# A change to a kernel

A Trainium2 kernel in Tile. Each change is traced through the code before it is run; then its result is given, and at the end why.

## The inputs

From the reference program:

~~~python
D_MODEL = 1024
BATCH = 1
SEQ = 128
DEPTH = 2
DEC_BATCH = 1
DEC_SEQ = 1024
PAST_LEN = 128
GRID_W = 64
EPS = 1e-6
D_CONV = 512
CONV_K = 31
NA_HEADS = 8
HEAD_DIM = 64
D_ATT = NA_HEADS * HEAD_DIM
NA_ROWS = 8
NA_COLS = 16
NA_QCB = 16
NA_KCB = NA_QCB + NA_COLS
ATT_SCALE = HEAD_DIM ** -0.5
Q_BLOCK = 128
D_IN_EVEN = 3 * D_CONV + 4 * D_ATT
SPLITS_EVEN = (D_CONV, 2 * D_CONV, 3 * D_CONV, 3 * D_CONV + D_ATT, 3 * D_CONV + 2 * D_ATT, 3 * D_CONV + 3 * D_ATT)
D_POOL = D_MODEL
POOL_WINDOWS = (2, 4, 8, 16)
POOL_GROUPS = 4
POOL_GD = D_POOL // POOL_GROUPS
kernel_name = 'hybrid_conv_natten_pool_diffusion_step'
_drawn_inputs = setup_inputs
def setup_inputs(seed: int = 0) -> dict:
    key = jax.random.key(seed)
    ks = jax.random.split(key, 32)
    def nrm(k, shape, s):
        return jax.random.normal(k, shape, jnp.float32) * s
    d = D_MODEL
    return {
        'x_prompt': nrm(ks[0], (BATCH, SEQ, d), 1.0),
        'x_sample': nrm(ks[1], (DEC_BATCH, DEC_SEQ, d), 1.0),
        'cache_k_0': nrm(ks[2], (DEC_BATCH, PAST_LEN, NA_HEADS, HEAD_DIM), 1.0),
        'cache_v_0': nrm(ks[3], (DEC_BATCH, PAST_LEN, NA_HEADS, HEAD_DIM), 1.0),
        'c': nrm(ks[4], (DEC_BATCH, d), 1.0),
        'c_ctx': nrm(ks[5], (d,), 1.0),
        'norm_g_0': 1.0 + nrm(ks[6], (d,), 0.02),
        'w_ada_0': nrm(ks[7], (d, 3 * d), 0.5 * d ** -0.5),
        'b_ada_0': nrm(ks[8], (3 * d,), 0.02),
        'w_in_0': nrm(ks[9], (d, D_IN_EVEN), d ** -0.5),
        'conv_w_0': nrm(ks[10], (CONV_K, D_CONV), CONV_K ** -0.5),
        'conv_b_0': nrm(ks[11], (D_CONV,), 0.01),
        'conv_ln_g_0': 1.0 + nrm(ks[12], (D_CONV,), 0.02),
        'conv_ln_b_0': nrm(ks[13], (D_CONV,), 0.01),
        'q_norm_0': 1.0 + nrm(ks[14], (HEAD_DIM,), 0.02),
        'k_norm_0': 1.0 + nrm(ks[15], (HEAD_DIM,), 0.02),
        'rpb_0': nrm(ks[16], (NA_HEADS, 2 * NA_ROWS - 1, 2 * NA_COLS - 1), 0.1),
        'w_out_0': nrm(ks[17], (D_CONV + D_ATT, d), (D_CONV + D_ATT) ** -0.5),
        'norm_g_1': 1.0 + nrm(ks[18], (d,), 0.02),
        'w_ada_1': nrm(ks[19], (d, 3 * d), 0.5 * d ** -0.5),
        'b_ada_1': nrm(ks[20], (3 * d,), 0.02),
        'w_in_1': nrm(ks[21], (d, 2 * D_POOL), d ** -0.5),
        'pool_w_1': nrm(ks[22], (POOL_GROUPS, POOL_GD, POOL_GD), POOL_GD ** -0.5),
        'pool_scale_1': 1.0 + nrm(ks[23], (D_POOL,), 0.02),
        'w_out_1': nrm(ks[24], (D_POOL, d), D_POOL ** -0.5),
    }
def setup_inputs(seed=0):
    import zlib
    import numpy as np
    out = dict(_drawn_inputs(seed))
    spreads = {}
    factors = {'cache_k_0': 7.048,
     'cache_v_0': 5.5,
     'norm_g_0': 2.836,
     'conv_b_0': 8.0,
     'conv_ln_g_0': 8.0,
     'conv_ln_b_0': 38.186,
     'q_norm_0': 8.0,
     'k_norm_0': 3.024,
     'rpb_0': 200.0,
     'norm_g_1': 8.0,
     'b_ada_1': 4.28,
     'pool_scale_1': 68.002}
    for name, (base, spread) in spreads.items():
        noise = np.random.default_rng([zlib.crc32(name.encode()), seed]).standard_normal(out[name].shape)
        drawn = base * np.exp(spread * noise) if base else spread * noise
        out[name] = jnp.asarray(drawn.astype(out[name].dtype))
    for name, factor in factors.items():
        out[name] = (out[name] * factor).astype(out[name].dtype)
    return out
~~~

## The kernel

This version passes the check below. Parts that the changes do not touch are left out, as marked.

~~~python
from collections import deque
from contextlib import ExitStack
import numpy as np
import concourse.bass as bass
import concourse.tile as tile
from concourse import mybir
from concourse.masks import make_identity
F32 = mybir.dt.float32
F32R = mybir.dt.float32r
AF = mybir.ActivationFunctionType
ALU = mybir.AluOpType
AX = mybir.AxisListType
P = 128
EPS = 1e-6
NEG = -1e30
D = 1024
G = 384
SLOT = 1536
WUNIT = 1024
V_C, V_CC, V_NG, V_BA, V_CB, V_LG, V_LB, V_PS, V_QN, V_KN = 0, 8, (16, 48), (24, 56), 80, 84, 88, 92, 100, 101
CB = (0, 8, 24, 32)
JT = (0, 1, 1, 2)
RS = ((0, 0, 0, 0, 0, 1, 2, 3), (4, 5, 6, 7, 8, 8, 8, 8))
DR0 = ((7, 6, 5, 4, 3, 3, 3, 3), (3, 3, 3, 3, 3, 2, 1, 0))
def body(tc, A, O):
    nc = tc.nc
    with ExitStack() as ctx:
        const = ctx.enter_context(tc.tile_pool(name="const", bufs=1))
        wp = ctx.enter_context(tc.tile_pool(name="wp", bufs=2))
        arena = ctx.enter_context(tc.tile_pool(name="arena", bufs=1))
        tmpp = ctx.enter_context(tc.tile_pool(name="tmpp", bufs=5))
        smp = ctx.enter_context(tc.tile_pool(name="smp", bufs=8))
        psp = ctx.enter_context(tc.tile_pool(name="psp", bufs=1, space=bass.MemoryType.PSUM))
        _body(tc, nc, A, O, const, wp, arena, tmpp, smp, psp)
def _body(tc, nc, A, O, const, wp, arena, tmpp, smp, psp):
    ve, se, gp, te, sy = nc.vector, nc.scalar, nc.gpsimd, nc.tensor, nc.sync
    uid = [0]
    def nm(s):
        uid[0] += 1
        return f"{s}_{uid[0]}"
    def slot(i, dtype=F32, name="s"):
        return arena.tile([P, SLOT], dtype, tag=f"S{i}", bufs=1, name=nm(name))
    def bank(tag):
        return psp.tile([P, 512], F32, tag=tag, bufs={"mm": 4, "tp": 2, "cv": 2}[tag], name=nm(tag))
    def tmp(name="t"):
        return tmpp.tile([P, 512], F32, tag="t", name=nm(name))
    def small(n=16, name="sm"):
        t = smp.tile([P, 16], F32, tag="sm", name=nm(name))
        return t[:, :n]
    def gr_tile(dtype=F32):
        return const.tile([P, 2048], dtype, tag="gr", name=nm("gr"))
    gr = gr_tile()
    def gtile(i):
        return gr[:, i * 512 : (i + 1) * 512]
    def f(ap):
        return ap.bitcast(F32)
    ident = const.tile([P, P], F32, name="ident")
    make_identity(nc, ident)
    mhalf = const.tile([P, 16], F32, name="mhalf")
    gp.memset(mhalf, -0.5)
    one = const.tile([P, 1], F32, name="one")
    gp.memset(one, 1.0)
    corr = {}
    for w in (2, 4, 8, 16):
        t = const.tile([P, w], F32, name=f"corr{w}")
# ... lines 66 to 71 left out
    for r0, src, n in (
        (V_C, A["c"][0], 8), (V_CC, A["c_ctx"], 8), (V_NG[0], A["norm_g_0"], 8), (V_BA[0], A["b_ada_0"], 24),
    ):
        (se if r0 == V_CC else sy).dma_start(rows[r0 : r0 + n, :P], src.rearrange("(r p) -> r p", p=P))
    XS = (12, 13, 14, 15, 17, 19, 20, 12, 13)
    def x_src(t):
        return A["x_prompt"][0] if t == 8 else A["x_sample"][0, t * P : (t + 1) * P, :]
    xt = {}
    def load_x(t):
        xt[t] = slot(XS[t], name="x")[:, :D]
        last["x"] = sy.dma_start(xt[t], x_src(t)).ins
    def rstd_of(ss, n, scale, width=1):
        r = small(width, "rstd")
        gp.tensor_scalar(r, ss, scale, EPS, ALU.mult, ALU.add)
        gp.tensor_tensor(r, r, mhalf[:, :width], ALU.pow)
        return r
    normal = set()
    def norm_x(t):
        if t in normal:
            return
        normal.add(t)
        if t not in xt:
            load_x(t)
        ss = small(1, "ss")
        se.activation(slot(18, name="junk")[:, :D], xt[t], AF.Square, accum_out=ss)
        r = rstd_of(ss, D, 1.0 / D)
        ve.tensor_scalar(xt[t], xt[t], r, None, ALU.mult)
    last = {}
# ... lines 100 to 102 left out
    V = const.tile([P, NV], F32, name="V")
    vps = bank("tp")
    te.transpose(out=vps[:, :NV0], in_=rows[:NV0, :P], identity=ident[:NV0, :NV0])
# ... lines 106 to 110 left out
    sc = const.tile([P, 8, 2], F32, name="sc")
    ve.tensor_scalar(sc.rearrange("p k c -> p c k"), cu.rearrange("p (c k) -> p c k", c=2), 0.5, None, ALU.mult)
    vq = const.tile([P, 12], F32, name="vq")
    qn8, lgh, lbh = vq[:, 0:1], vq[:, 1:5], vq[:, 5:9]
    kn = V[:, V_KN : V_KN + 1]
    convw = const.tile([P, 4, 32], F32, name="convw")
    rows2, cwn = tmp("rows2"), tmp("cwn")
    knb = const.tile([P, 64], F32, name="knb")
    late = [
        (rows2[r0 - NV0 : r0 - NV0 + n, :P], src.rearrange("(r p) -> r p", p=P))
        for r0, src, n in (
            (V_CB, A["conv_b_0"], 4), (V_NG[1], A["norm_g_1"], 8), (V_BA[1], A["b_ada_1"], 24),
            (V_LG, A["conv_ln_g_0"], 4), (V_LB, A["conv_ln_b_0"], 4), (V_PS, A["pool_scale_1"], 8),
        )
    ]
    for r0, src in ((V_QN, A["q_norm_0"]), (V_KN, A["k_norm_0"])):
# ... lines 127 to 132 left out
    def late_vectors():
        ps = bank("tp")
        te.transpose(out=ps[:, : NV - NV0], in_=rows2[: NV - NV0, :P], identity=ident[: NV - NV0, : NV - NV0])
        ve.tensor_copy(V[:, NV0:], ps[:, : NV - NV0])
        ve.tensor_scalar(qn8, V[:, V_QN : V_QN + 1], 0.125, None, ALU.mult)
        ve.tensor_scalar(lgh, V[:, V_LG : V_LG + 4], 0.5, None, ALU.mult)
        ve.tensor_scalar(lbh, V[:, V_LB : V_LB + 4], 0.5, None, ALU.mult)
        ps = bank("tp")
        for c in range(4):
            te.transpose(out=ps[:, c * 32 : c * 32 + 31], in_=cwn[:31, c * P : (c + 1) * P], identity=ident[:31, :31])
        ve.tensor_scalar(convw[:, :, :31], ps[:, :P].rearrange("p (c k) -> p c k", c=4)[:, :, :31], 0.5, None, ALU.mult)
    def split(raw, n=WUNIT):
        hi = wp.tile([P, WUNIT], F32R, tag="whi", bufs=4, name=nm("whi"))
        lo = wp.tile([P, WUNIT], F32R, tag="wlo", bufs=4, name=nm("wlo"))
        se.copy(hi[:, :n], raw[:, :n])
        ve.tensor_tensor(lo[:, :n], raw[:, :n], f(hi[:, :n]), ALU.subtract)
        return hi.rearrange("p (k c) -> p k c", c=256), lo.rearrange("p (k c) -> p k c", c=256)
    W0_AT = {1: ((0, 0),), 2: ((0, 1), (1, 0)), 3: ((1, 1),)}
    def load_raw0(c, u):
        wi = A["w_in_0"]
        mem = slot((18, 20)[c], name="raw")[:, :WUNIT] if u else None
        return load_raw([wi[:, c * P : (c + 1) * P], wi[:, 512 + c * P : 512 + (c + 1) * P]], (4 * u,), mem)[0]
    def load_raw(srcs, at=None, mem=None):
        raws = []
        nk = srcs[0].shape[0] // P if srcs else 0
        for k0 in at or range(0, nk, 4):
            n = min(4, nk - k0)
            raw = mem if mem is not None else wp.tile([P, WUNIT], F32, tag="raw", bufs=2, name=nm("raw"))
# ... lines 161 to 170 left out
    def wsl(units, part, k, c0, n):
        return units[k // 4][part][:, k % 4, c0 : c0 + n]
    def hsl(hs, part, k, g, a=0, n=G):
        return hs[g][k // 4][part][:, k % 4, a : a + n]
    def chain_ws(out, units, c0, hs, g, nk=8, ks=None):
        for k in ks or range(nk):
            for i, (a, b) in enumerate(((0, 0), (0, 1), (1, 0))):
                te.matmul(out, wsl(units, a, k, c0, P), hsl(hs, b, k, g), start=(k == 0 and i == 0), stop=(k == nk - 1 and i == 2))
    def chain_tok(out, units, hs, t):
        g, a = t // 3, (t % 3) * P
        for k in range(8):
            for i, (p, q) in enumerate(((0, 0), (0, 1), (1, 0))):
                te.matmul(out, hsl(hs, p, k, g, a, P), wsl(units, q, k, 0, 256), start=(k == 0 and i == 0), stop=(k == 7 and i == 2))
    streams, owed = [], [0.0]
    def bg(ns):
        owed[0] += ns
        i = 0
        while owed[0] > 0 and i < len(streams):
            v = next(streams[i], 0)
            if v == 0:
                del streams[i]
            elif v is None:
                i += 1
            else:
                owed[0] -= v
        owed[0] = min(owed[0], 0.0)
    def bg_until(cond):
        while streams and not cond():
            if next(streams[0], 0) == 0:
                del streams[0]
    paq, pad_ = deque(), [0.0]
    def dma_later(dst, src):
        with tc.issue_after(last["x"]):
            last["d"] = sy.dma_start(dst, src)
    def pa(ns):
        pad_[0] += ns
        while paq and pad_[0] > 0:
            cost, fn = paq.popleft()
            fn()
            pad_[0] -= cost
        if not paq:
            pad_[0] = 0.0
    SH = [const.tile([P, 8, 2], F32, name=f"SH{l}") for l in range(2)]
    SC = [const.tile([P, 8, 2], F32, name=f"SC{l}") for l in range(2)]
    gsc = [tc.dram_tile([2, D], F32, name=f"gsc{l}") for l in range(2)]
    def fin_shift(l, dst, src, k0, n):
        b = V[:, V_BA[l] + k0 : V_BA[l] + k0 + n].unsqueeze(2).broadcast_to([P, n, 2])
        ve.tensor_tensor(dst[:, k0 : k0 + n, :], src, b, ALU.add)
    def fin_scale(l, dst, src, k0, n):
        b = V[:, V_BA[l] + 8 + k0 : V_BA[l] + 8 + k0 + n].unsqueeze(2).broadcast_to([P, n, 2])
        g = V[:, V_NG[l] + k0 : V_NG[l] + k0 + n].unsqueeze(2).broadcast_to([P, n, 2])
        ve.tensor_tensor(dst[:, k0 : k0 + n, :], src, b, ALU.add)
        ve.scalar_tensor_tensor(dst[:, k0 : k0 + n, :], dst[:, k0 : k0 + n, :], 1.0, g, ALU.add, ALU.mult)
    WAS = (0, 1, 2, 3, 4, 5, 6, 7, 8, 9, 10, 11, 16, 21, 22, 23)
    ads = [const.tile([P, P], F32, name=f"ads{i}") for i in range(2)]
# ... lines 226 to 229 left out
    X_AT = {3: (3,)}
# ... lines 231 to 236 left out
        for kh in range(2):
# ... lines 238 to 258 left out
        te.transpose(out=adt[:, :98], in_=t[:98, :], identity=ident[:98, :98])
# ... lines 260 to 265 left out
        def __init__(self, ids):
            self.ids, self.i, self.j = ids, 0, 0
            self.t = None
        def w(self):
            self.i += 1
            return slot(self.ids[self.i % 2], name="wad")[:, :D].rearrange("p (k c) -> p k c", c=256)
        def acc(self):
            if self.t is None:
                self.t = [slot(i, name="ada") for i in self.ids[2:]]
            self.j += 1
            return self.t[0][:, (self.j % 2) * 512 : (self.j % 2 + 1) * 512]
        def prod(self, k):
            return self.t[1][:, (k % 2) * 512 : (k % 2 + 1) * 512]
    class TmpMem(SlotMem):
        nk = 2
        def w(self):
            return tmp("wad").rearrange("p (k c) -> p k c", c=256)
        def acc(self):
            self.j += 1
            return gtile(2 + self.j % 2)
        def prod(self, k):
            return gtile(k % 2)
    def ada_block(l, col, fin, mem):
        src = A[f"w_ada_{l}"]
        st = {}
# ... lines 291 to 303 left out
        def end():
            fin(st["acc"])
# ... lines 306 to 310 left out
    def ada_last():
        paq.append((0.0, ada_end.pop()))
    def pa_drain():
        while paq:
            paq.popleft()[1]()
    def cols_fin(l, fin, dst, k0):
        def fn(acc):
            b = bank("tp")
            t = ads[k0 // 2 % 2]
            rows4 = [(32 * (2 * i + c), acc[:, c * 256 + i * P : c * 256 + (i + 1) * P]) for i in range(2) for c in range(2)]
            for r, a in rows4:
                te.matmul(b[r : r + 1, :P], one, a, start=True, stop=True, tile_position=(0, r))
            for r, _ in rows4:
                ve.tensor_copy(t[r : r + 1, :], b[r : r + 1, :P])
            o = bank("tp")
            te.transpose(out=o[:, :97], in_=t[:97, :], identity=ident[:97, :97])
            fin(l, dst, o[:, :P].rearrange("p (i c r) -> p i c r", i=2, c=2)[:, :, :, 0], k0, 2)
        return fn
    def gate_fin(l, q, n):
        def fn(accs):
            b, r, r2 = bank("tp"), tmp("gr"), tmp("gb")
            sy.dma_start(r2[:33, :n], A[f"b_ada_{l}"][2 * D + q * n : 2 * D + (q + 1) * n].unsqueeze(0).broadcast_to([33, n]))
            ve.tensor_scalar(r2[:33, :n], r2[:33, :n], 0.5, None, ALU.mult)
            for c in range(2):
                te.matmul(b[32 * c : 32 * c + 1, :n], one, accs[c], start=True, stop=True, tile_position=(0, 32 * c))
            for c in range(2):
                p = slice(32 * c, 32 * c + 1)
                ve.scalar_tensor_tensor(r[p, :n], b[p, :n], 0.5, r2[p, :n], ALU.mult, ALU.add)
                sy.dma_start(gsc[l][c : c + 1, q * n : (q + 1) * n], r[p, :n])
        return fn
    def halves_fin(fin):
        return lambda acc: fin([acc[:, c * 256 : (c + 1) * 256] for c in range(2)])
# ... lines 343 to 362 left out
    def load_gates(l):
        gt = {}
        for c in range(2):
            for hf in range(2):
                gt[c, hf] = gtile(2 * c + hf)
                sy.dma_start(gt[c, hf], gsc[l][c : c + 1, hf * 512 : (hf + 1) * 512].broadcast_to([P, 512]))
        return gt
    def make_h(g, src, l, hs, then=None):
        for k in range(8):
            if then and k % 2 == 0:
# ... lines 373 to 385 left out
    def hslots(ids):
        return [
            tuple(slot(i, F32R, "h").rearrange("p (k t) -> p k t", t=G) for i in ids[2 * kh : 2 * kh + 2]) for kh in range(2)
        ]
    h0 = {}
    def make_h0(g, then=None):
        for t in range(3 * g, 3 * g + 3):
            norm_x(t)
        h0[g] = hslots(range(4 * g, 4 * g + 4))
        make_h(g, [xt[t] for t in range(3 * g, 3 * g + 3)], 0, h0, then)
    vs = tc.dram_tile([D, 512], F32, name="vscr")
    y0d = tc.dram_tile([9 * P, D], F32, name="y0scr")
    VP = const.tile([P, 512], F32, name="VP")
    US = (21, 22, 23)
    UW = 1198
    PIECES = {0: ((0, G, 0),), 1: ((G, G, 0),), 2: ((2 * G, 256, 0), (1024 + 15, P, 256))}
    zc, za, qkn = {}, {}, {}
    ut = {}
    def silu2(ps, out, n=G):
        th = tmp("th")
        se.activation(th[:, :n], ps, AF.Tanh, scale=0.5)
        ve.scalar_tensor_tensor(out, th[:, :n], 1.0, ps, ALU.add, ALU.mult)
    NPTS = (4, 10, 13, 14)
# ... lines 409 to 415 left out
        pr = z if k == 0 else gr[:, 1200 + (k % 2) * 400 : 1200 + (k % 2) * 400 + G]
# ... lines 417 to 424 left out
    def tap(c, g, k):
        u = ut[c]
        if k == NPTS[c]:
            accs[c, g] = bank("cv")
        z = zc[g][:, c, :]
        for off, n, o in PIECES[g]:
            src = u[:, off + k : off + k + n]
            acc = accs[c, g][:, o : o + n]
            zp = z[:, o : o + n]
            ve.scalar_tensor_tensor(
                zp if k == 30 else acc, src, convw[:, c, k : k + 1], zp if k == NPTS[c] else acc, ALU.mult, ALU.add
            )
# ... lines 437 to 454 left out
    def ln_stream():
        for g in range(3):
            for v in layer_norm(g):
                yield v
            normed.append(g)
    def layer_norm(g):
        st, bs = {}, []
        def stats_in(i):
            b = bank("tp")
            for c in range(4):
                te.transpose(out=b[:, c * P : (c + 1) * P], in_=zc[g][:, c, i * P : (i + 1) * P], identity=ident)
            bs.append(b)
        def stats(i):
            b = bs.pop(0)
            s6, mv = small(6, "bn"), small(2, "mv")
            ve.bn_stats(s6, b)
            ve.bn_aggr(mv, s6)
            r = rstd_of(mv[:, 1:2], 1, 1.0)
            mr = small(1, "mr")
            ve.tensor_scalar(mr, mv[:, 0:1], r, -1.0, ALU.mult, ALU.mult)
            y = gtile(i)
            se.activation(y, b, AF.Identity, bias=mr, scale=r)
            st[i] = y
        def act_in(c):
            b = bank("tp")
            for i in range(3):
                te.transpose(out=b[:, i * P : (i + 1) * P], in_=st[i][:, c * P : (c + 1) * P], identity=ident)
            bs.append(b)
        def act(c):
            b = bs.pop(0)
            x2 = tmp("x2")
            se.activation(x2[:, :G], b[:, :G], AF.Identity, bias=lbh[:, c : c + 1], scale=lgh[:, c : c + 1])
            th = tmp("th")
            se.activation(th[:, :G], x2[:, :G], AF.Tanh)
            ve.scalar_tensor_tensor(zc[g][:, c, :], th[:, :G], 1.0, x2[:, :G], ALU.add, ALU.mult)
# ... lines 490 to 521 left out
                    def then(k):
                        for w, pa_, pb_ in bs:
                            chain_ws(pa_[:, :G], w, 0, h0, g, ks=(k,))
                            chain_ws(pb_[:, :G], w, P, h0, g, ks=(k,))
# ... lines 526 to 541 left out
    def p_v(vb):
# ... lines 543 to 561 left out
        return fn
    def qk_at(t, pr):
        return qkn[t // 3, pr // 2][:, t % 3, (pr % 2) * 256 : (pr % 2) * 256 + 256]
    def p_qk(pr):
# ... lines 566 to 602 left out
    def p_gb(blk):
        def fn(W):
            if blk == 0:
                bg_until(lambda: len(done) >= 3)
                streams.append(ln_stream())
            for s in range(2):
                for g in range(3):
                    if g not in za:
                        za[g] = slot(21 + g, name="za").rearrange("p (k t) -> p k t", t=G)
                    b = bank("mm")
                    chain_ws(b[:, :G], W, s * P, h0, g)
                    silu2(b[:, :G], za[g][:, 2 * blk + s, :])
# ... lines 615 to 617 left out
    def p_ga(W0, W1):
        for g in range(3):
            for i in range(4):
                b = bank("mm")
                chain_ws(b[:, :G], (W0, W1)[i // 2], (i % 2) * P, h0, g)
                bg(1500)
                bg_until(lambda: len(normed) > g)
                t2 = tmp("t2")
                silu2(b[:, :G], t2[:, :G])
                z = zc[g][:, i, :]
                ve.tensor_tensor(z, z, t2[:, :G], ALU.mult)
            attention_ahead(g)
    TB = tc.dram_tile([16, 3, 8, 15, 32], F32, name="tbias")
    def bias_table():
        t = slot(16, name="neg")
        gp.memset(t[:, :1440], NEG)
        dma_later(TB.rearrange("a b c d e -> (a b) (c d e)"), t[:, :1440])
        rp = A["rpb_0"]
        cs = 3 * 8 * 15 * 32
        def fill(jt, cq, n, w0, dw, i0, di):
            dst = bass.AP(TB.tensor, TB.offset + cq * cs + jt * 3840 + w0, [[32, 120], [cs + dw, n], [1, 16]])
            src = bass.AP(rp.tensor, rp.offset + i0, [[31, 120], [di, n], [1, 16]])
            sy.dma_start(dst, src)
        fill(0, 0, 8, 0, 0, 15, -1)
        fill(0, 8, 8, 0, 1, 7, 0)
# ... lines 643 to 645 left out
    EX = tc.dram_tile([8, 16, 3, 8, 256], F32, name="texp")
    def bias_windows():
        for m in range(8):
            sy.dma_start(
                EX[m].rearrange("q j h k -> (q j h) k"),
                TB[:, :, :, 7 - m : 15 - m, :].rearrange("q j h r w -> (q j h) (r w)"),
            )
    hold = {}
    BS = ((0, 1), (8, 9))
    VS = (6, 7)
    QS = ((2, 3), (10, 11), (2, 3), (10, 11))
    KS = ((4, 5), (12, 14), (4, 5), (12, 14))
    KL = 16
    bias = {}
    def bias_init(hf):
        for e in range(2):
            bias[hf, e] = slot(BS[hf][e], name="bias").rearrange("p (j k) -> p j k", k=512)
            win = bias[hf, e][:, :, 128:512] if hf == 0 else bias[hf, e][:, :, 0:384]
            cx = bias[hf, e][:, :, 0:128] if hf == 0 else bias[hf, e][:, :, 384:512]
            (gp if hf else ve).memset(win, NEG)
            (gp if hf else ve).memset(cx, 0.0)
    def bias_load(pr, hf):
        runs = ((0, 5), (5, 6), (6, 7), (7, 8)) if hf == 0 else ((0, 1), (1, 2), (2, 3), (3, 4), (4, 8))
        for e in range(2):
            h = 2 * pr + e
            for a, b in runs:
                off = 128 + RS[0][a] * 32 if hf == 0 else (RS[1][a] - 4) * 32
                m = 7 - DR0[hf][a]
                sy.dma_start(
                    bias[hf, e][a * 16 : b * 16, :, off : off + 256],
                    EX[m : m + b - a, :, :, h, :].rearrange("m q j k -> (m q) j k"),
                )
    vwd = tc.dram_tile([4, 5, P, 512], F32, name="vwin")
    def ctx_v():
        flat = A["cache_v_0"][0].rearrange("m h d -> m (h d)")
        s = flat.rearrange("(r w) c -> r w c", r=4)
        for j in range(4):
            rot = CB[j] % 32
            if rot == 0:
                dma_later(vwd[j, 4], flat)
            else:
                d = vwd[j, 4].rearrange("(r w) c -> r w c", r=4)
                dma_later(d[:, : 32 - rot, :], s[:, rot:, :])
                dma_later(d[:, 32 - rot :, :], s[:, :rot, :])
    def v_windows():
        for j in range(4):
            sy.dma_start(
                vwd[j, 0:4].rearrange("x (r w) c -> (x r) (w c)", r=4),
                vs.rearrange("(g w) c -> g w c", w=64)[:, CB[j] : CB[j] + 32, :].rearrange("g w c -> g (w c)"),
            )
    def v_load(pr):
        vw = {}
        for jj in range(2):
            t = slot(VS[jj], name="vw")[:, :1280].rearrange("p (x c) -> p x c", c=P)
            sy.dma_start(t, vwd[2 * jj : 2 * jj + 2, :, :, pr * P : (pr + 1) * P].rearrange("j x m c -> m (j x) c"))
            for j in range(2):
                vw[2 * jj + j] = [t[:, 5 * j + x, :] for x in range(5)]
        return vw
    qkT = {}
    H = (slice(0, 64), slice(64, 128))
    def prep(pr):
        qs = [slot(i, F32R, "q")[:, :D] for i in QS[pr]]
        qc = tmp("qc")
        qp, ck = qc[:, 0 : 2 * P], qc[:, 2 * P : 3 * P]
        last["ck"] = sy.dma_start(ck, A["cache_k_0"][0].rearrange("m h d -> m (h d)")[:, pr * P : (pr + 1) * P]).ins
        banks = []
        for t0 in (0, 4, 8):
            b = bank("mm")
            for t in range(t0, min(9, t0 + 4)):
                o = b[:, (t - t0) * P : (t - t0 + 1) * P]
                if t < 8:
                    r = 2 * (t - t0)
                    o = b.rearrange("p (j r c) -> p r j c", j=4, c=16)[:, r : r + 2, :, :]
                te.transpose(out=o, in_=qk_at(t, pr)[:, 0:P], identity=ident)
            if t0 < 8:
                raw = tmp("qr")
                se.activation(raw, b, AF.Copy, scale=qn8)
                for e in range(2):
                    a = qs[e][H[e], t0 * P : t0 * P + 512]
                    gp.tensor_scalar(a, raw[H[e]], 1.0, 0.0, ALU.mult, ALU.add)
                    ve.tensor_tensor(qs[e][H[1 - e], t0 * P : t0 * P + 512], raw[H[e]], f(a), ALU.subtract)
            else:
                se.activation(qp[:, :P], b[:, :P], AF.Copy, scale=qn8)
        for t0 in (0, 4, 8):
            b = bank("mm")
            for t in range(t0, min(9, t0 + 4)):
                te.transpose(out=b[:, (t - t0) * P : (t - t0 + 1) * P], in_=qk_at(t, pr)[:, P : 2 * P], identity=ident)
            if t0 == 8:
                te.transpose(out=b[:, P : 2 * P], in_=ck, identity=ident)
            banks.append(b)
        ks = [slot(i, F32R, "k") for i in KS[pr]]
        kl = slot(KL, F32R, "kl") if pr % 2 else klg[0][:, :SLOT]
        b2 = banks[2]
        for i in range(2):
            raw = tmp("kr")
            se.activation(raw, banks[i], AF.Copy, scale=kn)
            o = slice(256 + i * 512, 768 + i * 512)
            for e in range(2):
                gp.tensor_scalar(ks[e][H[e], o], raw[H[e]], 1.0, 0.0, ALU.mult, ALU.add)
                ve.tensor_tensor(kl[H[e], o], raw[H[e]], f(ks[e][H[e], o]), ALU.subtract)
        raw = tmp("cr")
        se.copy(raw[:, :P], b2[:, P : 2 * P])
        cx = raw[:, :P].rearrange("p (r w) -> p r w", w=32).unsqueeze(2).broadcast_to([P, 4, 2, 32])
        for e in range(2):
            h = H[e]
            for o in (0, 1280):
                hv = ks[e][h, o : o + 256].rearrange("p (r a w) -> p r a w", a=2, w=32)
                lv = kl[h, o : o + 256].rearrange("p (r a w) -> p r a w", a=2, w=32)
                gp.tensor_scalar(hv, cx[h], 1.0, 0.0, ALU.mult, ALU.add)
                ve.tensor_tensor(lv, cx[h], f(hv), ALU.subtract)
            gp.dma_start(ks[e][H[1 - e], :], ks[e][h, :])
        se.activation(qp[:, P : 2 * P], b2[:, :P], AF.Copy, scale=kn)
        qkT[pr] = (qs, ks, kl, qp)
    def softmax_rows(p, ps, bias_ap, n):
        st = small(4, "st")
        if bias_ap is not None:
            ve.tensor_tensor_reduce(out=p, in0=ps, in1=bias_ap, scale=1.0, scalar=-3e38, op0=ALU.add, op1=ALU.max, accum_out=st[:, 0:1])
            src = p
        else:
            ve.tensor_reduce(st[:, 0:1], ps, AX.X, ALU.max)
            src = ps
        ve.tensor_scalar(st[:, 1:2], st[:, 0:1], -1.0, None, ALU.mult)
        se.activation(p, src, AF.Exp, bias=st[:, 1:2], accum_out=st[:, 2:3])
        ve.reciprocal(st[:, 3:4], st[:, 2:3])
        gp.tensor_scalar(p, p, st[:, 3:4], 0.0, ALU.mult, ALU.add)
    def za_tok(c, a, n):
        out = []
        while n > 0:
            g = a // G
            m = min(n, (g + 1) * G - a)
            out.append((za[g][:, c, a - g * G : a - g * G + m], m))
            a, n = a + m, n - m
        return out
    klg = []
    def attn_tile(pr, hf, j, vw):
        qs, ks, kl, qp = qkT[pr]
        pts, bs = [], [bank("mm"), bank("mm")]
        o = 0 if hf == 0 else 512
        qo = slice(hf * 512 + j * P, hf * 512 + (j + 1) * P)
        for i in range(2):
            for e in range(2):
                h = slice(0, P) if i == 0 else H[e]
                kv = (kl if i else ks[e])[h, o : o + 1024].rearrange("p (r c) -> p r c", c=64)[:, :, CB[j] : CB[j] + 32]
                te.matmul(bs[e].rearrange("p (r c) -> p r c", c=32), qs[e][h, qo], kv, start=(i == 0), stop=(i == 1))
        p2 = wp.tile([P, 2, 512], F32, tag="whi", bufs=4, name=nm("p"))
        pt = wp.tile([P, 2, 512], F32, tag="wlo", bufs=4, name=nm("pt"))
        st = small(8, "st")
        for e in range(2):
            ve.tensor_tensor_reduce(
                out=p2[:, e, :], in0=bs[e], in1=bias[hf, e][:, JT[j], :], scale=-1.0, scalar=3e38, op0=ALU.add, op1=ALU.min,
                accum_out=st[:, e : e + 1],
            )
            se.activation(p2[:, e, :], p2[:, e, :], AF.Exp, bias=st[:, e : e + 1], scale=-1.0, accum_out=st[:, 2 + e : 3 + e])
            ve.reciprocal(st[:, 4 + e : 5 + e], st[:, 2 + e : 3 + e])
            gp.tensor_scalar(p2[:, e, :], p2[:, e, :], st[:, 4 + e : 5 + e], 0.0, ALU.mult, ALU.add)
            tb = bank("tp")
            for i in range(4):
                te.transpose(out=tb[:, i * P : (i + 1) * P], in_=p2[:, e, i * P : (i + 1) * P], identity=ident)
            se.copy(pt[:, e, :], tb)
            pts.append(pt[:, e, :])
        ob = bank("cv")
        order = (4, 0, 1, 2) if hf == 0 else (1, 2, 3, 4)
        for i, x in enumerate(order):
            for e in range(2):
                te.matmul(
                    ob[64 * e : 64 * e + 64, :P], vw[j][x][:, 64 * e : 64 * e + 64], pts[e][:, i * P : (i + 1) * P],
                    start=(i == 0), stop=(i == 3),
                )
        r = 0
        for zp, m in za_tok(pr, hf * 512, 512):
            nr = m // 64
            zv = zp.rearrange("p (r c) -> p r c", c=64)[:, :, 16 * j : 16 * j + 16]
            ve.tensor_tensor(zv, ob[:, r * 16 : (r + nr) * 16].rearrange("p (r c) -> p r c", c=16), zv, ALU.mult)
            r += nr
    def attn_prompt(pr):
        qp = qkT[pr][3]
        pts = []
        for e in range(2):
            b = bank("mm")
            te.matmul(b[:, :P], qp[64 * e : 64 * e + 64, :P], qp[64 * e : 64 * e + 64, P : 2 * P], start=True, stop=True)
            p = wp.tile([P, WUNIT], F32, tag="whi", bufs=4, name=nm("p"))
            softmax_rows(p[:, :P], b[:, :P], None, P)
            tb = bank("tp")
            te.transpose(out=tb[:, :P], in_=p[:, :P], identity=ident)
            pt = wp.tile([P, WUNIT], F32, tag="wlo", bufs=4, name=nm("pt"))
            se.copy(pt[:, :P], tb[:, :P])
            pts.append(pt)
        ob = bank("cv")
        for e in range(2):
            te.matmul(ob[64 * e : 64 * e + 64, :P], VP[:, pr * P + 64 * e : pr * P + 64 * e + 64], pts[e][:, :P], start=True, stop=True)
        zv = za[2][:, pr, 256:384]
        ve.tensor_tensor(zv, ob[:, :P], zv, ALU.mult)
    def attention_ahead(g):
        if g == 0:
            pa_drain()
            klg.append(gr_tile(F32R))
            bias_init(0)
            bias_load(0, 0)
        elif g == 1:
            prep(0)
            with tc.issue_after(last["ck"]):
                hold["V"] = v_load(0)
        else:
            bias_init(1)
            bias_load(0, 1)
    def attention():
        nonlocal gr
        vw = hold["V"]
        for pr in range(4):
            attn_prompt(pr)
            for hf in range(2):
                for j in range(4):
                    attn_tile(pr, hf, j, vw)
                    if hf == 0 and j == 3 and pr < 3:
                        bias_load(pr + 1, 0)
                    if hf == 1 and j == 0 and pr < 3:
                        prep(pr + 1)
            if pr == 2:
                hold["R"] = load_right(0, (13, 15, 17, 2, 3, 4))
            if pr < 3:
                bias_load(pr + 1, 1)
                vw = v_load(pr + 1)
        gr = gr_tile()
    def load_right(l, ids):
        hi = [slot(i, F32R, "wrh").rearrange("p (k c) -> p k c", c=512) for i in ids[:3]]
        lo = [slot(i, F32R, "wrl").rearrange("p (k c) -> p k c", c=512) for i in ids[3:]]
        for k0 in range(0, 8, 2):
            raw = wp.tile([P, WUNIT], F32, tag="raw", bufs=2, name=nm("raw"))
            rv = raw.rearrange("p (k c) -> p k c", c=512)
            sy.dma_start(rv, A[f"w_out_{l}"][k0 * P : (k0 + 2) * P, 512:1024].rearrange("(k p) c -> p k c", p=P))
            for k in (k0, k0 + 1):
                if k % 2:
                    se.copy(hi[k // 3][:, k % 3, :], rv[:, k - k0, :])
                else:
                    gp.tensor_scalar(hi[k // 3][:, k % 3, :], rv[:, k - k0, :], 1.0, 0.0, ALU.mult, ALU.add)
                ve.tensor_tensor(lo[k // 3][:, k % 3, :], rv[:, k - k0, :], f(hi[k // 3][:, k % 3, :]), ALU.subtract)
        return hi, lo
    def zsplit(zt, t, ids):
        g, a = t // 3, (t % 3) * P
        hi, lo = (slot(i, F32R, "zs")[:, :D].rearrange("p (k t) -> p k t", t=P) for i in ids)
        for kh in range(2):
            src = zt[g, kh][:, :, a : a + P]
            se.copy(hi[:, 4 * kh : 4 * kh + 4, :], src)
            ve.tensor_tensor(lo[:, 4 * kh : 4 * kh + 4, :], src, f(hi[:, 4 * kh : 4 * kh + 4, :]), ALU.subtract)
        return hi, lo
    def out_left(zs, WL, blks=(0, 1)):
        b = bank("mm")
        for blk in blks:
            for k in range(8):
                for i, (p, q) in enumerate(((0, 0), (0, 1), (1, 0))):
                    te.matmul(
                        b[:, blk * 256 : (blk + 1) * 256], zs[p][:, k, :], wsl(WL[blk], q, k, 0, 256),
                        start=(k == 0 and i == 0), stop=(k == 7 and i == 2),
                    )
        return b
    def out_right(zs, WR):
        b = bank("mm")
        for k in range(8):
            for i, (p, q) in enumerate(((0, 0), (0, 1), (1, 0))):
                te.matmul(b, zs[p][:, k, :], WR[q][k // 3][:, k % 3, :], start=(k == 0 and i == 0), stop=(k == 7 and i == 2))
        return b
    def add_gated(y, b, hf, gate):
        t = tmp("og")
        ve.tensor_tensor(t, b, gate, ALU.mult)
        yv = y[:, hf * 512 : (hf + 1) * 512]
        gp.tensor_tensor(yv, yv, t, ALU.add)
    h1 = {}
    H1S = ((10, 11, 12, 14), (18, 21, 19, 22), (13, 15, 17, 16))
    def out0(WL, WR, gate):
        zt = {(g, kh): (zc, za)[kh][g] for g in range(3) for kh in range(2)}
        xn = []
        for t in range(9):
# ... lines 918 to 958 left out
    UPS = (0, 1)
    DS = ((2, 3), (6, 7))
    z1, dd = {}, {}
    PU0, PU1, PUW = 8, 8 + 1024 + 8, 8 + 1024 + 8 + 128 + 8
    SEG = ((0, PU0, G, 0, 1, 0), (1, PU0 + G, G, 0, 0, 0), (2, PU0 + 2 * G, 256, 0, 0, 1), (2, PU1, P, 256, 1, 1))
    def p_u(gi_):
# ... lines 965 to 989 left out
        return fn
    def pool_stream(u, hi, lo, w):
        for seg in SEG:
            pool_seg(u, seg, hi, lo, w)
            yield 1000.0 + 500 * w.bit_length()
    def pool_seg(u, seg, hi, lo, w):
        g, x0, n, o, first, last = seg
        src, s0 = u, 0
# ... lines 998 to 1021 left out
        def fn(W):
            for s in range(2):
                k = 2 * gi_ + s
                for g in range(3):
                    if (g, k // 4) not in z1:
                        z1[g, k // 4] = slot(Z1S[g][k // 4], name="z1").rearrange("p (k t) -> p k t", t=G)
                    b = bank("mm")
                    chain_ws(b[:, :G], W, s * P, h1, g)
                    silu2(b[:, :G], z1[g, k // 4][:, k % 4, :])
                    bg(3500)
                    pa(3000)
# ... lines 1033 to 1056 left out
    for pr in range(4):
        items.append(([wi0[:, 1536 + pr * P : 1536 + (pr + 1) * P], wi0[:, 2048 + pr * P : 2048 + (pr + 1) * P]], p_qk(pr)))
    for blk in range(2):
        items.append(([wi0[:, 3072 + blk * 256 : 3072 + (blk + 1) * 256]], p_gb(blk)))
    def keep(key, then=None):
        def fn(W):
            hold[key] = W
            if then:
                then()
        return fn
# ... lines 1067 to 1071 left out
    def go_out0():
        gate = load_gates(0)
        out0((hold["L0"], hold["L1"]), hold["R"], gate)
# ... lines 1075 to 1080 left out
    def go_out1():
        pa_drain()
        WR = load_right(1, (10, 11, 12, 14, 18, 21))
        gate = load_gates(1)
        out1((hold["L0"], hold["L1"]), WR, gate, z1)
    items.append(([A["w_out_1"][:, 256:512]], keep("L1", go_out1)))
    mem0 = SlotMem((12, 14, 15, 13))
    def ada_setup():
        for q in range(4):
            ada_block(1, q * 256, cols_fin(1, fin_shift, SH[1], 2 * q), mem0)
        for q in range(4):
            ada_block(1, D + q * 256, cols_fin(1, fin_scale, SC[1], 2 * q), mem0)
        ada_last()
    ada_setup()
    gstream = gate_stream(0)
    def bg_gate():
        for _ in gstream:
            pass
        if gstream in streams:
            streams.remove(gstream)
# ... lines 1101 to 1103 left out
    def ensure(i_split, i_raw):
        for j in range(len(items)):
            if j <= i_raw and j not in raws:
                raws[j] = load_raw(items[j][0])
            if j <= i_split and j not in units:
                units[j] = [split(*r) for r in raws[j]]
# ... lines 1110 to 1121 left out
_INS = ['x_prompt', 'x_sample', 'cache_k_0', 'cache_v_0', 'c', 'c_ctx', 'norm_g_0', 'w_ada_0', 'b_ada_0',
        'w_in_0', 'conv_w_0', 'conv_b_0', 'conv_ln_g_0', 'conv_ln_b_0', 'q_norm_0', 'k_norm_0', 'rpb_0',
        'w_out_0', 'norm_g_1', 'w_ada_1', 'b_ada_1', 'w_in_1', 'pool_w_1', 'pool_scale_1', 'w_out_1']
_OUTS = [(1, 128, 1024), (1, 1024, 1024), (1, 128, 8, 64), (1, 128, 8, 64)]
def kernel(**inputs):
# ... lines 1127 to 1131 left out
    for name in _INS:
        a = _np.ascontiguousarray(inputs[name])
        arrays[f"in_{name}"] = a
        a_in[name] = nc.dram_tensor(f"in_{name}", a.shape, mybir.dt.from_np(a.dtype), kind="ExternalInput").ap()
    for i, shape in enumerate(_OUTS):
        a_out.append(nc.dram_tensor(f"out_{i}", shape, mybir.dt.float32, kind="ExternalOutput").ap())
# ... lines 1138 to 1142 left out
~~~

## The check

Each version is built for the chip and then run in the instruction-level simulator with its race detector on. The run must end, and the outputs must be finite and agree with the reference within bounds. A version can fail by a data race, a semaphore race, a deadlock, NaN or inf, wrong values, a read of memory that it has not written, or a refusal by the build. The simulator fills memory that was never written with NaN and refuses most reads of bytes that still belong to an earlier tile. Tile gives a tile its slot at its first write; tiles of one tag take their slots in the order in which the code first writes them, while other ready work may be reordered; a deadlock over slots is found when the kernel is built. The race detector takes semaphore waits and drains, with what follows from them, as order. Queue order serves between TensorE's matmuls and transposes, except in the row-tile case below; on another engine it does not order a compute instruction's write after an earlier compute instruction's read, whatever the distance. It also counts as data races, when nothing orders them, two engines on one PSUM bank and 32-partition quadrant, reads included; two matmuls from different row tiles of one tiling mode into one bank and quadrant; and two Pool instructions in which different Q7 cores both read or both write the same 16 partitions, the cores being counted from each operand's start partition. A wait on an engine's compute instruction covers its earlier compute instructions. Most reads of SBUF or PSUM bytes last written under another tensor's name are refused, padding included.

## Change 1, to the kernel above

~~~diff
--- before.py
+++ after.py
@@ -652,10 +652,9 @@
             )
     hold = {}
     BS = ((0, 1), (8, 9))
-    VS = (6, 7)
-    QS = ((2, 3), (10, 11), (2, 3), (10, 11))
-    KS = ((4, 5), (12, 14), (4, 5), (12, 14))
-    KL = 16
+    QS = ((2, 3), (10, 11))
+    KS = ((4, 5), (None, 12))
+    VS = ((6, 7), (14, 16))
     bias = {}
     def bias_init(hf):
         for e in range(2):
@@ -696,7 +695,7 @@
     def v_load(pr):
         vw = {}
         for jj in range(2):
-            t = slot(VS[jj], name="vw")[:, :1280].rearrange("p (x c) -> p x c", c=P)
+            t = slot(VS[pr % 2][jj], name="vw")[:, :1280].rearrange("p (x c) -> p x c", c=P)
             sy.dma_start(t, vwd[2 * jj : 2 * jj + 2, :, :, pr * P : (pr + 1) * P].rearrange("j x m c -> m (j x) c"))
             for j in range(2):
                 vw[2 * jj + j] = [t[:, 5 * j + x, :] for x in range(5)]
@@ -704,68 +703,51 @@
     qkT = {}
     H = (slice(0, 64), slice(64, 128))
     def prep(pr):
-        qs = [slot(i, F32R, "q")[:, :D] for i in QS[pr]]
-        qc = tmp("qc")
-        qp, ck = qc[:, 0 : 2 * P], qc[:, 2 * P : 3 * P]
-        last["ck"] = sy.dma_start(ck, A["cache_k_0"][0].rearrange("m h d -> m (h d)")[:, pr * P : (pr + 1) * P]).ins
-        banks = []
-        for t0 in (0, 4, 8):
-            b = bank("mm")
-            for t in range(t0, min(9, t0 + 4)):
-                o = b[:, (t - t0) * P : (t - t0 + 1) * P]
-                if t < 8:
-                    r = 2 * (t - t0)
-                    o = b.rearrange("p (j r c) -> p r j c", j=4, c=16)[:, r : r + 2, :, :]
-                te.transpose(out=o, in_=qk_at(t, pr)[:, 0:P], identity=ident)
-            if t0 < 8:
-                raw = tmp("qr")
-                se.activation(raw, b, AF.Copy, scale=qn8)
-                for e in range(2):
-                    a = qs[e][H[e], t0 * P : t0 * P + 512]
-                    gp.tensor_scalar(a, raw[H[e]], 1.0, 0.0, ALU.mult, ALU.add)
-                    ve.tensor_tensor(qs[e][H[1 - e], t0 * P : t0 * P + 512], raw[H[e]], f(a), ALU.subtract)
-            else:
-                se.activation(qp[:, :P], b[:, :P], AF.Copy, scale=qn8)
-        for t0 in (0, 4, 8):
-            b = bank("mm")
-            for t in range(t0, min(9, t0 + 4)):
-                te.transpose(out=b[:, (t - t0) * P : (t - t0 + 1) * P], in_=qk_at(t, pr)[:, P : 2 * P], identity=ident)
-            if t0 == 8:
-                te.transpose(out=b[:, P : 2 * P], in_=ck, identity=ident)
-            banks.append(b)
-        ks = [slot(i, F32R, "k") for i in KS[pr]]
-        kl = slot(KL, F32R, "kl") if pr % 2 else klg[0][:, :SLOT]
-        b2 = banks[2]
-        for i in range(2):
-            raw = tmp("kr")
-            se.activation(raw, banks[i], AF.Copy, scale=kn)
+        st = {}
+        def two_parts(b, hi, lo, sc_):
+            se.activation(hi, b, AF.Copy, scale=sc_)
+            ve.scalar_tensor_tensor(lo, b, sc_, f(hi), ALU.mult, ALU.subtract)
+        def q_half(i):
+            if i == 0:
+                st["q"] = [slot(x, F32R, "q")[:, :D] for x in QS[pr % 2]]
+            b = bank("tp")
+            for t in range(4):
+                o = b.rearrange("p (j r c) -> p r j c", j=4, c=16)[:, 2 * t : 2 * t + 2, :, :]
+                te.transpose(out=o, in_=qk_at(4 * i + t, pr)[:, 0:P], identity=ident)
+            o = slice(i * 512, (i + 1) * 512)
+            two_parts(b, st["q"][0][:, o], st["q"][1][:, o], qn8)
+        def k_half(i):
+            b = bank("tp")
+            for t in range(4):
+                te.transpose(out=b[:, t * P : (t + 1) * P], in_=qk_at(4 * i + t, pr)[:, P : 2 * P], identity=ident)
+            if i == 0:
+                st["k"] = [slot(x, F32R, "k") if x is not None else gr_tile(F32R)[:, :SLOT] for x in KS[pr % 2]]
             o = slice(256 + i * 512, 768 + i * 512)
-            for e in range(2):
-                gp.tensor_scalar(ks[e][H[e], o], raw[H[e]], 1.0, 0.0, ALU.mult, ALU.add)
-                ve.tensor_tensor(kl[H[e], o], raw[H[e]], f(ks[e][H[e], o]), ALU.subtract)
-        raw = tmp("cr")
-        se.copy(raw[:, :P], b2[:, P : 2 * P])
-        cx = raw[:, :P].rearrange("p (r w) -> p r w", w=32).unsqueeze(2).broadcast_to([P, 4, 2, 32])
-        for e in range(2):
-            h = H[e]
-            for o in (0, 1280):
-                hv = ks[e][h, o : o + 256].rearrange("p (r a w) -> p r a w", a=2, w=32)
-                lv = kl[h, o : o + 256].rearrange("p (r a w) -> p r a w", a=2, w=32)
-                gp.tensor_scalar(hv, cx[h], 1.0, 0.0, ALU.mult, ALU.add)
-                ve.tensor_tensor(lv, cx[h], f(hv), ALU.subtract)
-            gp.dma_start(ks[e][H[1 - e], :], ks[e][h, :])
-        se.activation(qp[:, P : 2 * P], b2[:, :P], AF.Copy, scale=kn)
-        qkT[pr] = (qs, ks, kl, qp)
+            two_parts(b, st["k"][0][:, o], st["k"][1][:, o], kn)
+        def rest():
+            qc = tmp("qc")
+            ck = qc[:, 2 * P : 3 * P]
+            last["ck"] = sy.dma_start(ck, A["cache_k_0"][0].rearrange("m h d -> m (h d)")[:, pr * P : (pr + 1) * P]).ins
+            b = bank("tp")
+            te.transpose(out=b[:, 0:P], in_=qk_at(8, pr)[:, 0:P], identity=ident)
+            te.transpose(out=b[:, P : 2 * P], in_=qk_at(8, pr)[:, P : 2 * P], identity=ident)
+            te.transpose(out=b[:, 2 * P : 3 * P], in_=ck, identity=ident)
+            se.activation(qc[:, 0:P], b[:, 0:P], AF.Copy, scale=qn8)
+            se.activation(qc[:, P : 2 * P], b[:, P : 2 * P], AF.Copy, scale=kn)
+            cx = b[:, 2 * P : 3 * P].rearrange("p (r w) -> p r w", w=32).unsqueeze(2).broadcast_to([P, 4, 2, 32])
+            kh, kl = st["k"]
+            hv, lv = (x[:, 0:256].rearrange("p (r a w) -> p r a w", a=2, w=32) for x in (kh, kl))
+            se.copy(hv, cx)
+            ve.tensor_tensor(lv, cx, f(hv), ALU.subtract)
+            for x in (kh, kl):
+                gp.tensor_scalar(x[:, 1280:1536], f(x[:, 0:256]), 1.0, 0.0, ALU.mult, ALU.add)
+            qkT[pr] = (*st["q"], kh, kl, qc[:, : 2 * P])
+        return [lambda: q_half(0), lambda: q_half(1), lambda: k_half(0), lambda: k_half(1), rest]
     def softmax_rows(p, ps, bias_ap, n):
         st = small(4, "st")
-        if bias_ap is not None:
-            ve.tensor_tensor_reduce(out=p, in0=ps, in1=bias_ap, scale=1.0, scalar=-3e38, op0=ALU.add, op1=ALU.max, accum_out=st[:, 0:1])
-            src = p
-        else:
-            ve.tensor_reduce(st[:, 0:1], ps, AX.X, ALU.max)
-            src = ps
+        ve.tensor_reduce(st[:, 0:1], ps, AX.X, ALU.max)
         ve.tensor_scalar(st[:, 1:2], st[:, 0:1], -1.0, None, ALU.mult)
-        se.activation(p, src, AF.Exp, bias=st[:, 1:2], accum_out=st[:, 2:3])
+        se.activation(p, ps, AF.Exp, bias=st[:, 1:2], accum_out=st[:, 2:3])
         ve.reciprocal(st[:, 3:4], st[:, 2:3])
         gp.tensor_scalar(p, p, st[:, 3:4], 0.0, ALU.mult, ALU.add)
     def za_tok(c, a, n):
@@ -776,49 +758,60 @@
             out.append((za[g][:, c, a - g * G : a - g * G + m], m))
             a, n = a + m, n - m
         return out
-    klg = []
-    def attn_tile(pr, hf, j, vw):
-        qs, ks, kl, qp = qkT[pr]
-        pts, bs = [], [bank("mm"), bank("mm")]
+    def scores(pr, hf, j0):
+        qh, ql, kh, kl, _ = qkT[pr]
         o = 0 if hf == 0 else 512
-        qo = slice(hf * 512 + j * P, hf * 512 + (j + 1) * P)
+        ps = []
+        for j in (j0, j0 + 1):
+            bs = [bank("mm"), bank("mm")]
+            qo = slice(hf * 512 + j * P, hf * 512 + (j + 1) * P)
+            for i, (q, k) in enumerate(((qh, kh), (qh, kl), (ql, kh))):
+                for e in range(2):
+                    kv = k[H[e], o : o + 1024].rearrange("p (r c) -> p r c", c=64)[:, :, CB[j] : CB[j] + 32]
+                    te.matmul(bs[e].rearrange("p (r c) -> p r c", c=32), q[H[e], qo], kv, start=(i == 0), stop=(i == 2))
+            p2 = wp.tile([P, 2, 512], F32, tag="whi", bufs=4, name=nm("p"))
+            st = small(8, "st")
+            for e in range(2):
+                ve.tensor_tensor_reduce(
+                    out=p2[:, e, :], in0=bs[e], in1=bias[hf, e][:, JT[j], :], scale=-1.0, scalar=3e38, op0=ALU.add, op1=ALU.min,
+                    accum_out=st[:, e : e + 1],
+                )
+                se.activation(p2[:, e, :], p2[:, e, :], AF.Exp, bias=st[:, e : e + 1], scale=-1.0, accum_out=st[:, 2 + e : 3 + e])
+                ve.reciprocal(st[:, 4 + e : 5 + e], st[:, 2 + e : 3 + e])
+                gp.tensor_scalar(p2[:, e, :], p2[:, e, :], st[:, 4 + e : 5 + e], 0.0, ALU.mult, ALU.add)
+            ps.append(p2)
+        return ps
+    def values(pr, hf, j0, ps, vw):
+        pts = []
         for i in range(2):
+            pt = wp.tile([P, 2, 512], F32, tag="wlo", bufs=4, name=nm("pt"))
             for e in range(2):
-                h = slice(0, P) if i == 0 else H[e]
-                kv = (kl if i else ks[e])[h, o : o + 1024].rearrange("p (r c) -> p r c", c=64)[:, :, CB[j] : CB[j] + 32]
-                te.matmul(bs[e].rearrange("p (r c) -> p r c", c=32), qs[e][h, qo], kv, start=(i == 0), stop=(i == 1))
-        p2 = wp.tile([P, 2, 512], F32, tag="whi", bufs=4, name=nm("p"))
-        pt = wp.tile([P, 2, 512], F32, tag="wlo", bufs=4, name=nm("pt"))
-        st = small(8, "st")
-        for e in range(2):
-            ve.tensor_tensor_reduce(
-                out=p2[:, e, :], in0=bs[e], in1=bias[hf, e][:, JT[j], :], scale=-1.0, scalar=3e38, op0=ALU.add, op1=ALU.min,
-                accum_out=st[:, e : e + 1],
-            )
-            se.activation(p2[:, e, :], p2[:, e, :], AF.Exp, bias=st[:, e : e + 1], scale=-1.0, accum_out=st[:, 2 + e : 3 + e])
-            ve.reciprocal(st[:, 4 + e : 5 + e], st[:, 2 + e : 3 + e])
-            gp.tensor_scalar(p2[:, e, :], p2[:, e, :], st[:, 4 + e : 5 + e], 0.0, ALU.mult, ALU.add)
-            tb = bank("tp")
-            for i in range(4):
-                te.transpose(out=tb[:, i * P : (i + 1) * P], in_=p2[:, e, i * P : (i + 1) * P], identity=ident)
-            se.copy(pt[:, e, :], tb)
-            pts.append(pt[:, e, :])
+                tb = bank("cv" if (i, e) == (1, 0) else "tp")
+                for x in range(4):
+                    te.transpose(out=tb[:, x * P : (x + 1) * P], in_=ps[i][:, e, x * P : (x + 1) * P], identity=ident)
+                if (i, e) == (1, 1):
+                    ve.tensor_copy(pt[:, e, :], tb)
+                else:
+                    se.copy(pt[:, e, :], tb)
+            pts.append(pt)
         ob = bank("cv")
         order = (4, 0, 1, 2) if hf == 0 else (1, 2, 3, 4)
-        for i, x in enumerate(order):
-            for e in range(2):
-                te.matmul(
-                    ob[64 * e : 64 * e + 64, :P], vw[j][x][:, 64 * e : 64 * e + 64], pts[e][:, i * P : (i + 1) * P],
-                    start=(i == 0), stop=(i == 3),
-                )
+        for i in range(2):
+            for n, x in enumerate(order):
+                for e in range(2):
+                    te.matmul(
+                        ob[64 * e : 64 * e + 64, i * P : (i + 1) * P], vw[j0 + i][x][:, 64 * e : 64 * e + 64],
+                        pts[i][:, e, n * P : (n + 1) * P], start=(n == 0), stop=(n == 3),
+                    )
         r = 0
         for zp, m in za_tok(pr, hf * 512, 512):
             nr = m // 64
-            zv = zp.rearrange("p (r c) -> p r c", c=64)[:, :, 16 * j : 16 * j + 16]
-            ve.tensor_tensor(zv, ob[:, r * 16 : (r + nr) * 16].rearrange("p (r c) -> p r c", c=16), zv, ALU.mult)
+            zv = zp.rearrange("p (r c) -> p r c", c=64)[:, :, 16 * j0 : 16 * j0 + 32].rearrange("p r (j c) -> p r j c", j=2)
+            ov = ob[:, : 2 * P].rearrange("p (j r c) -> p r j c", j=2, c=16)[:, r : r + nr, :, :]
+            ve.tensor_tensor(zv, ov, zv, ALU.mult)
             r += nr
     def attn_prompt(pr):
-        qp = qkT[pr][3]
+        qp = qkT[pr][4]
         pts = []
         for e in range(2):
             b = bank("mm")
@@ -838,11 +831,11 @@
     def attention_ahead(g):
         if g == 0:
             pa_drain()
-            klg.append(gr_tile(F32R))
             bias_init(0)
             bias_load(0, 0)
         elif g == 1:
-            prep(0)
+            for piece in prep(0):
+                piece()
             with tc.issue_after(last["ck"]):
                 hold["V"] = v_load(0)
         else:
@@ -850,21 +843,27 @@
             bias_load(0, 1)
     def attention():
         nonlocal gr
-        vw = hold["V"]
-        for pr in range(4):
-            attn_prompt(pr)
-            for hf in range(2):
-                for j in range(4):
-                    attn_tile(pr, hf, j, vw)
-                    if hf == 0 and j == 3 and pr < 3:
-                        bias_load(pr + 1, 0)
-                    if hf == 1 and j == 0 and pr < 3:
-                        prep(pr + 1)
-            if pr == 2:
-                hold["R"] = load_right(0, (13, 15, 17, 2, 3, 4))
-            if pr < 3:
-                bias_load(pr + 1, 1)
-                vw = v_load(pr + 1)
+        steps = [(pr, hf, j0) for pr in range(4) for hf in range(2) for j0 in (0, 2)]
+        vw = {0: hold["V"]}
+        pieces = []
+        sc_ = {0: scores(*steps[0])}
+        for s, (pr, hf, j0) in enumerate(steps):
+            i = s % 4
+            if i == 0:
+                pieces = prep(pr + 1) if pr < 3 else []
+            if s + 1 < len(steps):
+                sc_[s + 1] = scores(*steps[s + 1])
+                if pr < 3 and i in (0, 2):
+                    bias_load(pr + 1, hf)
+            for piece in pieces[2 * i : 2 * i + 2]:
+                piece()
+            values(pr, hf, j0, sc_.pop(s), vw[pr])
+            if i == 2 and pr < 3:
+                vw[pr + 1] = v_load(pr + 1)
+            if i == 3:
+                attn_prompt(pr)
+                if pr == 2:
+                    hold["R"] = load_right(0, (13, 15, 17, 2, 3, 4))
         gr = gr_tile()
     def load_right(l, ids):
         hi = [slot(i, F32R, "wrh").rearrange("p (k c) -> p k c", c=512) for i in ids[:3]]
~~~

### Trace

1. The hunks in order.
- Constants: `QS`/`KS` are now indexed by `pr % 2`, `KL` goes, and `VS` gets two pairs. Slots: 2, 3, 10, 11 for q; 4, 5, the `gr` tag and 12 for k; 6, 7, 14, 16 for v.
- `v_load`: the slot is chosen by pair parity.
- `prep`: returns five pieces. Full 128-partition hi/lo tiles, banks from tag `tp` instead of `mm`, no `gp.dma_start` half copy.
- `softmax_rows`: the bias branch is removed.
- `attn_tile` is split into `scores` (two j per call, `mm` banks, `whi`) and `values` (`tp`/`cv` banks, `wlo`).
- `attn_prompt`: index 4 of `qkT`.
- `attention_ahead`: `klg` is gone and the pieces run at once.
- `attention`: 16 steps, scores one step ahead.

2. Step schedule. `steps` has pr 0..3, hf 0..1, j0 0/2, and `i = s % 4`. At s=0, `scores` of step 1 (0,0,2) is coded, then `bias_load(1,0)`. Is bias half 0 still needed for pair 0? No, steps 0 and 1 are its only users and both are coded before. At s=2, `scores(3)` is (0,1,2), then `bias_load(1,1)`: the same order holds. At s=3, `scores(4)` needs `qkT[1]`. The pieces go `[0:2]` at i=0, `[2:4]` at i=1 and `[4:6]` (only `rest`) at i=2, so `qkT[1]` is set at s=2. At s=15 no scores are issued and `sc_.pop(15)` was filled at s=14.

3. Slot lives. `prep(2)` rewrites 2, 3 (s=4) and 4, 5 (s=5). Pair 0's last scores are step 3, coded at s=2. `prep(3)` rewrites 10, 11, `gr`, 12 from s=8; pair 1's last scores are step 7, coded at s=6. `v_load(2)` at s=6 takes 6, 7, last read by `values` at s=3. `v_load(3)` at s=10 takes 14, 16, last read at s=7. `load_right(0, (13, 15, 17, 2, 3, 4))` at s=11 follows `scores(11)`, the last user of 2, 3, 4, and `prep(3)`'s last read of `qkn` at s=10. Every new tile follows the old tile's readers in code.

4. The `gr` tag has one buffer. Does a held `gr` block `prep(1)`? Its first write is now in `k_half(0)` at s=1, later than the old `klg` write in `prep(0)`. `p_ga` has run `bg_until(lambda: len(normed) > g)` for every g, so the printed `gtile` users in `layer_norm` precede it, and `pa_drain()` runs at g=0. Pair 3 takes a fresh `gr` tile after pair 1's readers, and `gr = gr_tile()` follows all. Closed.

5. q and k contents. `se.activation(hi, b, AF.Copy, scale=sc_)` writes a float32r tile; `ve.scalar_tensor_tensor(lo, b, sc_, f(hi), ALU.mult, ALU.subtract)` gives b·s − hi. One tensor input is in PSUM, one in SBUF, and the scalar is a [P,1] pointer, so the Vector engine's limit of one PSUM tensor input, which the Trainium skill states, holds. The read of `f(hi)` puts the Vector read of the bank after the Scalar read. q columns: piece t writes r = 2t, 2t+1 for j = 0..3, so q for tile j sits at j·128, matching `qo`.

6. k columns. The halves write 256..768 and 768..1280. `rest` writes 0..256 (4·2·32 = 256), then `gp.tensor_scalar(x[:, 1280:1536], f(x[:, 0:256]), ...)`. Is anything in 0..1536 unwritten? No. hf 0 reads 0..1024 and hf 1 reads 512..1536. Pool touches SBUF only and starts at partition 0 on both operands. In `rest`, Scalar reads the bank three times and Vector then waits on `hv`, which covers the earlier Scalar reads.

7. Scores matmuls. K is 64, so e=0 and e=1 are different row tiles. Do they share a bank? `bs = [bank("mm"), bank("mm")]`, one bank per e, so no. Each group has start at i=0 and stop at i=2; the terms are qh·kh + qh·kl + ql·kh, the usual three-part product. The old form held the q remainder in the other half and reached the same sum.

8. `values`. `ob` carries two groups, columns 0..128 and 128..256, in one bank. Does the second `start` break the first? The Trainium skill's PSUM page says `first_mm` clears bits over the bank × quadrants and not data; the i loop is outermost, so group 0 has finished for both e before group 1 starts. e=0 and e=1 sit on different quadrants, and K=128 is one row tile. Output: hf 0 gives pieces m=384 and 128 (nr 6 and 2), hf 1 gives 256 and 256 (nr 4 and 4). `ov` is p r j c with shape [128, nr, 2, 16]; `zv` is the same with columns 16·j0..16·j0+32. Tile order is right.

9. Banks of `tp`. `prep(0)` now uses `tp` inside `p_ga`, where `ln_stream` may still be suspended holding `tp` banks. Could that lock? The pending readers (`stats`, `act`) need nothing from `prep(0)`, so the banks free up. In `values`, tb uses `tp`, `tp`, `cv`, `tp` and `ob` takes `cv`: two `cv` banks, the first read by `se.copy` before `ob` is needed.

10. `tmp`. `qc` of pair 0 lives until `attn_prompt(0)` at s=3, while `qc` of pair 1 is written at s=2. Two of five are held; the attention loop takes no other `tmp`. The tag `sm` has 8, and at most a few are alive.

11. `whi` has 4 buffers. At s, p2 of step s (2) and of step s+1 (2) may live together. At s=3, `values(3)` releases two, step 4 holds two, and `attn_prompt(0)` needs two. With all four free this works. What if a prefetched weight unit (2 `whi`, 2 `wlo`) is still held? Then the prompt's p would wait for p2 of step 4, whose transposes in `values(4)` come after the prompt's `tp` banks in tag order: a cycle. Whether `split` of the next item is coded ahead of `attention()` is decided in lines 1067 to 1071 and 1110 to 1121, which are left out, so this cannot be settled either way. In `p_ga` itself W0 and W1 occupy all four, and they are released when it ends.

12. Correction of scope for step 11: at other steps, a shortage of `whi` only delays the lookahead, because `scores` uses no `tp` bank and `values(s)` can go first. Only the prompt at i=3 couples the two tags. `wlo` needs two per `values` and two per prompt; two suffice.

13. Prompt and the rest. `qkT[pr][4]` is `qc[:, :256]`, q at 0..128 and k at 128..256, both written in `rest`. Its two score matmuls use separate banks. `softmax_rows` is called only with None in the printed code. `last["ck"]` is set by `rest` before `tc.issue_after(last["ck"])`.

14. Weighing. No printed line yields a race, an unwritten read or a wrong index. The riskiest new access is the pair of `whi` tiles for the step ahead, next to the prompt's p. It closes with `bufs=4` if no weight unit is held over attention; a slot deadlock is the main residual risk. The next riskiest, the shared `ob` bank, closes by the i loop being outermost. The forecast is a pass.

Verdict before the run: it passes the check (chance of passing: 64 in 100).

### Result

The version passed the check.

## Why change 1 passed

A near version deadlocked:

~~~text
DeadlockException: Deadlock detected!
Tile raw_848_6418 (needed by I-6419, InstDMACopy from kernel.py::874) is waiting for a slot of tag 'raw' of pool 'wp' (bufs=2); all of that tag's slots are held by raw_846_6406, raw_847_6412.
Tile wrh_840_6400 (needed by I-6408, InstTensorScalarPtr from kernel.py::879) is waiting for a slot of tag 'S13' of pool 'arena' (bufs=1); all of that tag's slots are held by qk_359_3503.
Tile wrh_841_6401 (needed by I-6416, InstTensorCopy from kernel.py::877) is waiting for a slot of tag 'S15' of pool 'arena' (bufs=1); all of that tag's slots are held by qk_364_3582.
[cut]
~~~

From that version to this one:

~~~diff
--- before.py
+++ after.py
@@ -718,9 +718,9 @@
             two_parts(b, st["q"][0][:, o], st["q"][1][:, o], qn8)
         def k_half(i):
-            if i == 0:
-                st["k"] = [slot(x, F32R, "k") if x is not None else gr_tile(F32R)[:, :SLOT] for x in KS[pr % 2]]
             b = bank("tp")
             for t in range(4):
                 te.transpose(out=b[:, t * P : (t + 1) * P], in_=qk_at(4 * i + t, pr)[:, P : 2 * P], identity=ident)
+            if i == 0:
+                st["k"] = [slot(x, F32R, "k") if x is not None else gr_tile(F32R)[:, :SLOT] for x in KS[pr % 2]]
             o = slice(256 + i * 512, 768 + i * 512)
             two_parts(b, st["k"][0][:, o], st["k"][1][:, o], kn)
@@ -850,6 +850,6 @@
         for s, (pr, hf, j0) in enumerate(steps):
             i = s % 4
-            if i == 0 and pr < 3:
-                pieces = prep(pr + 1)
+            if i == 0:
+                pieces = prep(pr + 1) if pr < 3 else []
             if s + 1 < len(steps):
                 sc_[s + 1] = scores(*steps[s + 1])
~~~

The place that could break is the refill of `pieces` at the last pair. At s=12 `i == 0` and `pr` is 3, and the passing line sets `pieces = prep(pr + 1) if pr < 3 else []`, so s=12 to 14 run no piece. All reads of pair 3's `qk_at` then end with `rest` at s=10, ahead of `load_right(0, (13, 15, 17, 2, 3, 4))` at s=11.

The near version's `if i == 0 and pr < 3` leaves the five `prep(3)` pieces in `pieces`, and s=12 to 14 run them again. The qk tiles gain readers coded after `load_right`, so the message's `wrh_840_6400` and `wrh_841_6401` wait for S13 and S15, held by `qk_359_3503` and `qk_364_3582`; `raw_848_6418` is stuck behind them.

Late readers alone only delay `load_right`. Why they never run is likely the following, the message being cut: both rerun `q_half` hold the two `tp` banks and wait for S10 and S11, which scores of steps 14 and 15 still read. Those scores need `whi` buffers that only `values(12)` frees, and it needs `tp`.

The rule that fits the code and the message is that a slot is freed only after all its tile's coded readers. The moved `st["k"]` line is inert, since a slot is taken at first write.

On a chip. No chip run of this version is shown, and a pass in the simulator leaves that open.

The trace in hindsight. Step 3 comes nearest to deciding it: "`prep(3)`'s last read of `qkn` at s=10", before `load_right` at s=11. That holds only because of `else []`, which the trace never quotes; step 2 runs the pieces for the first pair and passes over s=12 to 14, the one place where the near version breaks. Step 14 ranks `whi` and the shared `ob` bank above it. Step 11 rests on left-out lines, as it says; the pass settles that the build finds no slot cycle there, and that the `tp` use of step 9 gives none. If step 11's cycle is right, the pass also means that no weight unit held two `whi` buffers over attention.

To carry over. When a pipelined loop keeps a list of deferred pieces across trips, run the last trips by hand and check that the list is emptied. Leftover pieces add late readers to tiles whose single slot an earlier-coded load already waits for, and the wait becomes a deadlock when those readers cannot run.
